# Expert phase of the MoE: step order, weight-slot schedule and the placement of the extra-rows step

A Trainium2 kernel in raw Bass, reviewed for correctness before it was run.

## The reference

~~~python
import jax, jax.numpy as jnp
from jax import lax
import numpy as np
D_MODEL = 1024
BATCH = 1
SEQ = 512
DEPTH = 1
CONV_WIDTH = 512
CONV_KERNEL = 31
N_HEADS = 8
HEAD_K = 64
HEAD_V = 64
KEY_DIM = N_HEADS * HEAD_K
VAL_DIM = N_HEADS * HEAD_V
SHORT_CONV = 4
CHUNK = 64
N_GROUPS = 4
EXPERTS_PER_GROUP = 8
N_EXPERTS = N_GROUPS * EXPERTS_PER_GROUP
TOP_K = 2
D_EXPERT = 256
EPS = 1e-6
IN_SPLITS = (2 * CONV_WIDTH, KEY_DIM, KEY_DIM, VAL_DIM, VAL_DIM, N_HEADS, N_HEADS, D_MODEL, D_MODEL)
D_IN = 2 * CONV_WIDTH + 2 * KEY_DIM + 2 * VAL_DIM + 2 * N_HEADS + 2 * D_MODEL
kernel_name = 'hybrid_conformer_gdn_hiermoe'
def split_cols(z, sizes):
    offs = [int(o) for o in np.cumsum(sizes)[:-1]]
    return jnp.split(z, offs, axis=-1)
def rms_norm(x, gain):
    x32 = x.astype(jnp.float32)
    y = x32 * lax.rsqrt(jnp.mean(x32 * x32, axis=-1, keepdims=True) + EPS)
    return (y * gain.astype(jnp.float32)).astype(x.dtype)
def layer_norm(x, gain, bias):
    x32 = x.astype(jnp.float32)
    mu = jnp.mean(x32, axis=-1, keepdims=True)
    xc = x32 - mu
    y = xc * lax.rsqrt(jnp.mean(xc * xc, axis=-1, keepdims=True) + EPS)
    return (y * gain.astype(jnp.float32) + bias.astype(jnp.float32)).astype(x.dtype)
def l2_normalize(x):
    x32 = x.astype(jnp.float32)
    return x32 * lax.rsqrt(jnp.sum(x32 * x32, axis=-1, keepdims=True) + EPS)
def causal_depthwise_conv(x, w):
    k, c = w.shape
    return lax.conv_general_dilated(
        x, w.reshape(k, 1, c).astype(x.dtype), window_strides=(1,),
        padding=((k - 1, 0),), dimension_numbers=('NWC', 'WIO', 'NWC'),
        feature_group_count=c)
def to_chunks(t):
    b, t_len, h, d = t.shape
    return t.reshape(b, t_len // CHUNK, CHUNK, h, d).transpose(1, 0, 3, 2, 4)
def gated_delta_rule(q, k, v, beta, g):
    b, t_len, h, dk = q.shape
    dv = v.shape[-1]
    qc, kc, vc = to_chunks(q), to_chunks(k), to_chunks(v)
    bc = to_chunks(beta[..., None])[..., 0]
    gcum = jnp.cumsum(to_chunks(g[..., None])[..., 0], axis=-1)
    causal = jnp.tril(jnp.ones((CHUNK, CHUNK), dtype=bool))
    strict = jnp.tril(jnp.ones((CHUNK, CHUNK), dtype=bool), -1)
    decay = jnp.exp(jnp.where(causal, gcum[..., :, None] - gcum[..., None, :], -jnp.inf))
    kk = jnp.einsum('nbhid,nbhjd->nbhij', kc, kc)
    lower = jnp.where(strict, bc[..., :, None] * kk * decay, 0.0)
    eye = jnp.eye(CHUNK, dtype=jnp.float32)
    rhs = jnp.concatenate([vc * bc[..., None], kc * (bc * jnp.exp(gcum))[..., None]], axis=-1)
    sol = lax.linalg.triangular_solve(lower + eye, rhs, left_side=True, lower=True, unit_diagonal=True)
    u, w = sol[..., :dv], sol[..., dv:]
    qk = jnp.einsum('nbhid,nbhjd->nbhij', qc, kc) * decay
    q_dec = qc * jnp.exp(gcum)[..., None]
    k_dec = kc * jnp.exp(gcum[..., -1:] - gcum)[..., None]
    g_last = jnp.exp(gcum[..., -1])
    def step(state, xs):
        qk_i, q_i, k_i, u_i, w_i, gl = xs
        v_new = u_i - jnp.einsum('bhck,bhkv->bhcv', w_i, state)
        o = jnp.einsum('bhck,bhkv->bhcv', q_i, state) + jnp.einsum('bhij,bhjv->bhiv', qk_i, v_new)
        state = state * gl[..., None, None] + jnp.einsum('bhck,bhcv->bhkv', k_i, v_new)
        return state, o
    s0 = jnp.zeros((b, h, dk, dv), dtype=jnp.float32)
    _, o = lax.scan(step, s0, (qk, q_dec, k_dec, u, w, g_last))
    return o.transpose(1, 0, 3, 2, 4).reshape(b, t_len, h, dv)
def hybrid_mixer(h, w_in, conv_dw_w, conv_dw_b, conv_ln_gain, conv_ln_bias, w_conv_out,
                 gdn_conv_w, gdn_a_log, gdn_dt_bias, gdn_norm_gain, w_gdn_out, w_out):
    bsz, t_len, _ = h.shape
    z = h @ w_in
    c_in, q, k, v, zg, b_raw, a_raw, gate_c, gate_d = split_cols(z, IN_SPLITS)
    u = c_in[..., :CONV_WIDTH] * jax.nn.sigmoid(c_in[..., CONV_WIDTH:])
    u = causal_depthwise_conv(u, conv_dw_w) + conv_dw_b.astype(u.dtype)
    u = jax.nn.silu(layer_norm(u, conv_ln_gain, conv_ln_bias))
    y_conv = u @ w_conv_out
    qkv = jax.nn.silu(causal_depthwise_conv(jnp.concatenate([q, k, v], axis=-1), gdn_conv_w))
    q, k, v = split_cols(qkv, (KEY_DIM, KEY_DIM, VAL_DIM))
    q = l2_normalize(q.reshape(bsz, t_len, N_HEADS, HEAD_K)) * (HEAD_K ** -0.5)
    k = l2_normalize(k.reshape(bsz, t_len, N_HEADS, HEAD_K))
    v = v.reshape(bsz, t_len, N_HEADS, HEAD_V).astype(jnp.float32)
    beta = jax.nn.sigmoid(b_raw.astype(jnp.float32))
    g = -jnp.exp(gdn_a_log.astype(jnp.float32)) * jax.nn.softplus(
        a_raw.astype(jnp.float32) + gdn_dt_bias.astype(jnp.float32))
    o = gated_delta_rule(q, k, v, beta, g)
    o = rms_norm(o, gdn_norm_gain) * jax.nn.silu(zg.reshape(bsz, t_len, N_HEADS, HEAD_V).astype(jnp.float32))
    y_delta = o.reshape(bsz, t_len, VAL_DIM).astype(h.dtype) @ w_gdn_out
    y = jax.nn.sigmoid(gate_c) * y_conv + jax.nn.sigmoid(gate_d) * y_delta
    return y @ w_out
def hierarchical_moe(h, w_router_group, b_router_group, w_router_expert, b_router_expert,
                     w_expert_gate, w_expert_up, w_expert_down):
    bsz, t_len, d = h.shape
    t = h.reshape(-1, d)
    n_tok = t.shape[0]
    group_p = jax.nn.softmax((t @ w_router_group).astype(jnp.float32) + b_router_group.astype(jnp.float32), axis=-1)
    gp, gi = lax.top_k(group_p, 1)
    exp_logits = ((t @ w_router_expert).astype(jnp.float32) + b_router_expert.astype(jnp.float32)
                  ).reshape(n_tok, N_GROUPS, EXPERTS_PER_GROUP)
    sel = jnp.take_along_axis(exp_logits, gi[:, :, None], axis=1)[:, 0]
    ep = jax.nn.softmax(sel, axis=-1)
    ev, ei = lax.top_k(ep, TOP_K)
    ev = ev / jnp.sum(ev, axis=-1, keepdims=True)
    weights = gp * ev
    expert_id = gi * EXPERTS_PER_GROUP + ei
    combine = jnp.sum(jax.nn.one_hot(expert_id, N_EXPERTS, dtype=jnp.float32) * weights[..., None], axis=1)
    combine = combine.astype(t.dtype)
    out = jnp.zeros_like(t)
    for e in range(N_EXPERTS):
        hid = jax.nn.silu(t @ w_expert_gate[e]) * (t @ w_expert_up[e])
        out = out + combine[:, e:e + 1] * (hid @ w_expert_down[e])
    return out.reshape(bsz, t_len, d)
def setup_inputs(seed: int = 0) -> dict:
    key = jax.random.key(seed)
    ks = jax.random.split(key, 24)
    L = DEPTH
    def nrm(k, shape, scale):
        return jax.random.normal(k, shape, dtype=jnp.float32) * scale
    def gain(k, shape):
        return 1.0 + 0.01 * jax.random.normal(k, shape, dtype=jnp.float32)
    dt = jnp.exp(jax.random.uniform(ks[12], (L, N_HEADS), minval=np.log(1e-3), maxval=np.log(1e-1)))
    return {
        'x': nrm(ks[0], (BATCH, SEQ, D_MODEL), 1.0),
        'norm_mix_gain': gain(ks[1], (L, D_MODEL)),
        'w_in': nrm(ks[2], (L, D_MODEL, D_IN), D_MODEL ** -0.5),
        'conv_dw_w': nrm(ks[3], (L, CONV_KERNEL, CONV_WIDTH), CONV_KERNEL ** -0.5),
        'conv_dw_b': nrm(ks[4], (L, CONV_WIDTH), 0.01),
        'conv_ln_gain': gain(ks[5], (L, CONV_WIDTH)),
        'conv_ln_bias': nrm(ks[6], (L, CONV_WIDTH), 0.01),
        'w_conv_out': nrm(ks[7], (L, CONV_WIDTH, D_MODEL), CONV_WIDTH ** -0.5),
        'gdn_conv_w': nrm(ks[8], (L, SHORT_CONV, 2 * KEY_DIM + VAL_DIM), SHORT_CONV ** -0.5),
        'gdn_a_log': jnp.log(jax.random.uniform(ks[9], (L, N_HEADS), minval=1.0, maxval=16.0)),
        'gdn_dt_bias': jnp.log(jnp.expm1(dt)),
        'gdn_norm_gain': gain(ks[10], (L, HEAD_V)),
        'w_gdn_out': nrm(ks[11], (L, VAL_DIM, D_MODEL), VAL_DIM ** -0.5),
        'w_out': nrm(ks[13], (L, D_MODEL, D_MODEL), D_MODEL ** -0.5),
        'norm_ffn_gain': gain(ks[14], (L, D_MODEL)),
        'w_router_group': nrm(ks[15], (L, D_MODEL, N_GROUPS), D_MODEL ** -0.5),
        'b_router_group': nrm(ks[16], (L, N_GROUPS), 0.01),
        'w_router_expert': nrm(ks[17], (L, D_MODEL, N_EXPERTS), D_MODEL ** -0.5),
        'b_router_expert': nrm(ks[18], (L, N_EXPERTS), 0.01),
        'w_expert_gate': nrm(ks[19], (L, N_EXPERTS, D_MODEL, D_EXPERT), D_MODEL ** -0.5),
        'w_expert_up': nrm(ks[20], (L, N_EXPERTS, D_MODEL, D_EXPERT), D_MODEL ** -0.5),
        'w_expert_down': nrm(ks[21], (L, N_EXPERTS, D_EXPERT, D_MODEL), D_EXPERT ** -0.5),
        'final_norm_gain': gain(ks[22], (D_MODEL,)),
    }
def reference(x, norm_mix_gain, w_in, conv_dw_w, conv_dw_b, conv_ln_gain, conv_ln_bias, w_conv_out,
              gdn_conv_w, gdn_a_log, gdn_dt_bias, gdn_norm_gain, w_gdn_out, w_out,
              norm_ffn_gain, w_router_group, b_router_group, w_router_expert, b_router_expert,
              w_expert_gate, w_expert_up, w_expert_down, final_norm_gain):
    for l in range(DEPTH):
        h = rms_norm(x, norm_mix_gain[l])
        x = x + hybrid_mixer(h, w_in[l], conv_dw_w[l], conv_dw_b[l], conv_ln_gain[l], conv_ln_bias[l],
                             w_conv_out[l], gdn_conv_w[l], gdn_a_log[l], gdn_dt_bias[l], gdn_norm_gain[l],
                             w_gdn_out[l], w_out[l])
        h = rms_norm(x, norm_ffn_gain[l])
        x = x + hierarchical_moe(h, w_router_group[l], b_router_group[l], w_router_expert[l],
                                 b_router_expert[l], w_expert_gate[l], w_expert_up[l], w_expert_down[l])
    return rms_norm(x, final_norm_gain)
_drawn_inputs = setup_inputs
def setup_inputs(seed=0):
    import zlib
    import numpy as np
    out = dict(_drawn_inputs(seed))
    spreads = {}
    factors = {'norm_mix_gain': 3.958,
     'conv_dw_b': 3.702,
     'conv_ln_gain': 5.928,
     'conv_ln_bias': 6.505,
     'gdn_norm_gain': 3.866,
     'norm_ffn_gain': 3.301,
     'b_router_group': 5.264,
     'b_router_expert': 3.43,
     'final_norm_gain': 5.655}
    for name, (base, spread) in spreads.items():
        noise = np.random.default_rng([zlib.crc32(name.encode()), seed]).standard_normal(out[name].shape)
        drawn = base * np.exp(spread * noise) if base else spread * noise
        out[name] = __import__('jax').numpy.asarray(drawn.astype(out[name].dtype))
    for name, factor in factors.items():
        out[name] = (out[name] * factor).astype(out[name].dtype)
    return out
~~~

## The kernel before

This version passed the check below.

Parts that the change does not touch are left out, as marked.

~~~python
from contextlib import ExitStack
import concourse.bass as bass
from concourse import mybir
F32 = mybir.dt.float32
FR = mybir.dt.float32r
I32 = mybir.dt.int32
ACT = mybir.ActivationFunctionType
ALU = mybir.AluOpType
AX = mybir.AxisListType
P = 128
EPS = 1e-6
NEG = -1e30
class Signals:
    def __init__(self, nc, ctx):
        self.nc, self.ctx, self.sems, self.count = nc, ctx, {}, {}
    def __getitem__(self, name):
        if name not in self.sems:
            self.sems[name] = self.ctx.enter_context(self.nc.semaphore(name))
        return self.sems[name]
    def tell(self, ins, name, by=1):
        ins.then_inc(self[name], by)
        self.count[name] = self.count.get(name, 0) + by
        return self.count[name]
def hybrid_layer(nc, a, out, h2_rows, y_rows, h2T_keep, CAP):
    _, T, D = a["x"].shape
    KT = D // P
    NT = T // P
    CW = a["w_conv_out"].shape[1]
    TAPS = a["conv_dw_w"].shape[1]
    CF = CW // P
    H = a["gdn_a_log"].shape[1]
    VD = a["w_gdn_out"].shape[1]
    DK = VD // H
    NP = H // 2
    ST = a["gdn_conv_w"].shape[1]
    NG = a["w_router_group"].shape[2]
    NE = a["w_router_expert"].shape[2]
    EG = NE // NG
    DE = a["w_expert_gate"].shape[3]
    JE = DE // P
    HALF = 512
    NH2 = D // HALF
    WSLOT = KT * HALF
    ESLOT = 3 * KT * DE
    NFIX = 6
    WIDE = (8, 13, 18, 23)
    NARROW = 64
    REST = CAP - NARROW
    NW = NFIX + len(WIDE)
    NPAIR = (NE - NW) // 2
    NSLOT = 6
    HOME = (5, 2, 3, 0, 4, 1)
    EXTRA = NE
    BROAD = WIDE + (EXTRA,)
    GRP = 4
    HG = GRP * (T // P)
    SB = 16
    NB = P // SB
    HP = P // 2
    NR = NG + NE
    NZ = 2 * T // P
    NO_ROW = 4096.0
    C_CONV, C_Q = 0, 2 * CW
    C_K, C_V, C_ZG = C_Q + VD, C_Q + 2 * VD, C_Q + 3 * VD
    C_AB = C_Q + 4 * VD
    C_GC, C_GD = C_AB + 2 * H, C_AB + 2 * H + D
    with ExitStack() as ctx:
        S = Signals(nc, ctx)
# ... lines 69 to 73 left out
        ARENA = 52800
        row_idx = ctx.enter_context(nc.sbuf_tensor("row_idx", [P, 2, NE], I32))
        row_half = ctx.enter_context(nc.sbuf_tensor("row_half", [P, NE], I32))
        order_i = ctx.enter_context(nc.sbuf_tensor("order_i", [1, NE], I32))
        flag_i = ctx.enter_context(nc.sbuf_tensor("flag_i", [1, 1], I32))
# ... lines 79 to 91 left out
        R_HT = take(KT * T)
        R_RING = take(3 * WSLOT)
        R_SIG = take(2 * KT * T)
        R_EXP = take(0)
        R_QK = take(2 * NP * T)
        R_VTOK = take(NT * VD)
        R_KDEC = take(NT * VD)
        R_QKT = take(H * T)
        R_U = take(H * T)
        R_ZG = take(NT * VD)
        assert top[0] - R_RING >= 6 * ESLOT
        R_UP = take(CF * (T + TAPS - 1))
        R_ACC = take(CF * T)
        R_TMP = take(4 * T)
        def parts(name, off, *shape, dt=FR):
# ... lines 107 to 109 left out
            with ExitStack() as below:
                if off > 0:
                    below.enter_context(nc.sbuf_tensor(f"{name}_below", [P, off], F32))
                v = below.enter_context(nc.sbuf_tensor(name, [P, n], dt))[:, :]
# ... lines 114 to 117 left out
        WP = KT * P
        NSL = 4
# ... lines 120 to 124 left out
        BP = CF * P
# ... lines 126 to 137 left out
        arena = ctx.enter_context(nc.sbuf_tensor("arena", [P, ARENA], F32))
# ... lines 139 to 144 left out
        MT = at(R_SIG, H, NT, P)
# ... lines 146 to 156 left out
        U = at(R_U, H, NT, P)
        zgT = at(R_ZG, NP, T)
        NSTG = 2
# ... lines 160 to 177 left out
        R_MASK = take(7 * P + 24)
# ... lines 179 to 181 left out
        R_REC = R_MASK + P + NB + SB
# ... lines 183 to 193 left out
        SC = NT * H
# ... lines 195 to 205 left out
        EPART = KT * DE
        slot_at = [R_RING + i * ESLOT for i in range(NSLOT)]
        wgu = [at(o, 2, KT, DE) for o in slot_at]
        wg, wu = ([w[:, i, :, :] for w in wgu] for i in range(2))
        wd = [at(o + 2 * EPART, JE, D) for o in slot_at]
        assert slot_at[-1] + ESLOT <= R_ZG and EPART == JE * D
        R_Y = R_ZG
        ysb = [at(R_Y + i * D, D) for i in range(2)]
        R_S2 = R_RING + 2 * WSLOT
        assert R_Y + 2 * D <= R_UP
        gain2 = at(R_S2, D)
        gain3 = at(slot_at[HOME[2]], D)
        wr = at(R_S2 + 2 * D, KT, NR)
        NL = 64
        wr_wide = [at(R_S2 + 2 * D + k * NR, NL) for k in range(KT)]
        o2 = R_S2 + 2 * D + KT * NR + NL - NR
        assert o2 + D <= R_RING + 3 * WSLOT
        R_HE = (R_UP + 3 * D, R_MASK)
        heT_x = at(R_MASK + D, KT, REST)
        heT = [at(o, KT, CAP) for o in R_HE]
        heT_p = [at(o, KT, 2 * NARROW) for o in R_HE]
        NHS = 3
        hs = [at(R_UP + i * D, D) for i in range(NHS)]
        h2T = at(R_RING + WSLOT, KT, T)
        h2T_all = at(slot_at[5], KT, T)
        h2 = at(R_UP, NT, D)
        rt = R_TMP
        NRT = NT * NE
# ... lines 234 to 242 left out
        R_SORT = R_Y + 2 * NT * CAP + 4 * NRT
# ... lines 244 to 258 left out
        assert e0 == R_E0 and o2 == R_O2 and 2 * DE <= 5 * NRT
        hidT = at(R_E0, JE, CAP)
        hidT_n = at(R_E0, JE, NARROW)
        hidT_x = at(R_E0, JE, REST)
        sil, hid = at(rt, DE), at(rt + DE, DE)
        assert e0 + JE * CAP <= rt + 4 * T, (e0 + JE * CAP - rt)
        KH = KT // 2
        osil = at(slot_at[1], T)
        h2f = at(slot_at[4], NT, D)
        ohid = at(R_UP, JE, T)
        zero = at(R_ZG, D)
        gath = [at(R_EXP + 2 * c * D, 2, D) for c in range(NT)]
        bank = [ctx.enter_context(nc.psum_tensor(f"bank{i}", [P, 512], F32))[:, :] for i in range(8)]
        steps = [0, EXTRA] + list(range(1, NE))
        NSTEP = len(steps)
        step_of = {s: i for i, s in enumerate(steps)}
        def outs(i):
            return i + 1 + sum(s in BROAD for s in steps[:i + 1])
        def rows_of(s):
            return CAP if s in WIDE else REST if s == EXTRA else NARROW
        def slot_of(s):
            return HOME[s % NSLOT]
        groups = [(0, 1), (EXTRA,), (2, 3), (4, 5)]
        col_of = {s: HOME[s] for s in range(NFIX)}
        col_of[EXTRA] = NFIX // 2
        idx_col = {g: HOME[groups[g][0]] - NFIX // 2 for g in (0, 2, 3)}
        idx_col[1] = NFIX // 2
        for s in range(NFIX, NE):
            if s in WIDE:
                col_of[s] = idx_col[len(groups)] = NFIX + WIDE.index(s)
                groups.append((s,))
            elif groups[-1][0] in WIDE or len(groups[-1]) == 2:
                col_of[s] = idx_col[len(groups)] = NW + sum(g[0] >= NFIX and len(g) == 2 for g in groups)
                groups.append((s,))
            else:
                col_of[s] = col_of[s - 1] + NPAIR
                groups[-1] += (s,)
        group_of = {s: g for g, members in enumerate(groups) for s in members}
        assert sorted(col_of[s] for s in range(NE) if s >= NFIX) == list(range(NFIX, NE))
        ring_of = {g: g - (g > 1) for g in range(len(groups)) if g != 1}
        in_ring = {r: g for g, r in ring_of.items()}
        def size_of(g):
            return sum(rows_of(s) for s in groups[g])
        def bc(ap, shape):
            return ap.to_broadcast(shape)
        def heads(v):
            return v.rearrange("p (h d) -> p h d", h=H)
        def per_head(s, c):
            return bc(s[:, c, :].unsqueeze(2), [P, H, DK])
        jobs = {}
        dw_bank = [6, 7]
        win = a["w_in"][0].rearrange("(p k) n -> p k n", k=KT)
        chunks = [("glu0", None), ("glu1", None), ("k", win[:, :, C_K:C_K + VD]), ("q", win[:, :, C_Q:C_Q + VD]),
                  ("v", win[:, :, C_V:C_V + VD]),
                  ("gd0", win[:, :, C_GD:C_GD + HALF]), ("gd1", win[:, :, C_GD + HALF:C_GD + D]),
                  ("zg", win[:, :, C_ZG:C_ZG + VD]),
                  ("gc0", win[:, :, C_GC:C_GC + HALF]), ("gc1", win[:, :, C_GC + HALF:C_GC + D]),
                  ("wco", a["w_conv_out"][0].rearrange("(f p) n -> p f n", p=P)),
                  ("wgo", a["w_gdn_out"][0].rearrange("(f p) n -> p f n", p=P)),
                  ("wo0", a["w_out"][0].rearrange("(k p) n -> p k n", p=P)[:, :, 0:HALF]),
                  ("wo1", a["w_out"][0].rearrange("(k p) n -> p k n", p=P)[:, :, HALF:D])]
        cidx = {n: i for i, (n, _) in enumerate(chunks)}
        NWIN = cidx["wco"]
        NPC = WSLOT // WP
        place, arrived = {}, {}
        for n in range(NWIN):
            loads = 16 * (n // 2 + 1) + (16 if n >= cidx["glu0"] else 0)
            place[n], arrived[n] = R_RING + (n % 2) * WSLOT, (f"ld_w{n % 2}", loads)
        place[cidx["wco"]], arrived[cidx["wco"]] = R_RING, ("ld_w0", 16 * (NWIN // 2 + 2))
        place[cidx["wgo"]], arrived[cidx["wgo"]] = R_RING + WSLOT, ("ld_w1", 16 * (NWIN // 2 + 2))
        place[cidx["wo0"]], arrived[cidx["wo0"]] = R_RING, ("ld_w0", 16 * (NWIN // 2 + 3))
        place[cidx["wo1"]], arrived[cidx["wo1"]] = R_U, ("ld_w2", 16)
        FIRST_GATE = cidx["gd0"] * NPC
        def pslot(s):
            return s % NSL if s < FIRST_GATE else s % 2
        def raw(s):
            w = at(place[s // NPC], KT, HALF)
            i = s % NPC
            return w[:, :, i * P:(i + 1) * P]
        def as_raw(v, s):
            return v.rearrange("p (k n) -> p k n", n=P)
        LAST_PIECE = NWIN * NPC - 1
# ... lines 341 to 345 left out
        def slot_user(s):
            if s < NSL:
                return None
            return s - NSL if s < FIRST_GATE else (s - 4 if s < FIRST_GATE + 2 else s - 2)
        block = ctx.enter_context(nc.Block())
        @block.tensor
        def _(pe):
            used = [None] * 8
            order = list(range(8))
            held = []
            def begin(name, freed_by, b=None):
                if b is None:
                    b = next(i for i in order if i not in held)
# ... lines 359 to 380 left out
            NS = TAPS + 3
# ... lines 382 to 532 left out
            def join_X(hh, s):
                for h in hh:
# ... lines 535 to 539 left out
                    for c in range(NT):
                        for lo in range(0, P, 2 * s):
                            J, I = slice(lo, lo + s), slice(lo + s, lo + 2 * s)
# ... lines 543 to 545 left out
            def join_D(hh, s):
                for h in hh:
# ... lines 548 to 552 left out
                    for c in range(NT):
                        for lo in range(0, P, 2 * s):
                            J, I = slice(lo, lo + s), slice(lo + s, lo + 2 * s)
                            ins = pe.matmul(b[J, c * P + lo + s:c * P + lo + 2 * s], Xm[I, q, c, J], U[I, h, c, I],
                                            start=True, stop=True)
                        if s < HP:
                            J, I = slice(0, s), slice(s, 2 * s)
                            ins = pe.matmul(b[I, c * P:c * P + s], U[I, h, c, I], Xm[I, q, c, J], start=True, stop=True)
                    end(ins, ("D", h, s), "D_mm")
            NPR = SB // 2
# ... lines 563 to 777 left out
            end(ins, "rows", "route_mm")
            b = begin("order", ("sorted", 2), 5)
            wait(pe, "perm_ready", 2)
            pe.matmul(b[0:1, 0:NE], e_col[0:NE, :], perm[0:NE, :], start=True, stop=True)
# ... lines 782 to 787 left out
            end(ins, "rows_e", "route_mm")
            b = begin("sorted", ("sorted", 8), 7)
            wait(pe, "perm_ready", 5)
            for q in range(2):
# ... lines 792 to 796 left out
            for q in range(2):
                ins = pe.matmul(b[0:CAP, (2 + q) * NE:(3 + q) * NE], rows_e[0:NE, q, :], perm[0:NE, :], start=True,
                                stop=True)
            end(ins, "sorted", "route_mm")
            for b in range(5):
                wait(pe, *used[b])
            def ex_tr(g):
                n = size_of(g)
                wait(pe, f"ld_h{g % NHS}", 16 * (g // NHS + 1))
                wait(pe, "heT", g)
                for k in range(KT):
                    ins = pe.transpose(bank[k // KH][:, (k % KH) * n:(k % KH + 1) * n],
                                       hs[g % NHS][0:n, :].rearrange("p (q k) -> p k q", k=KT)[:, k, :], ident[0:n, 0:n])
                ins.then_inc(S["ex_tr"], 1)
            extra_at = [None]
            def weights(s):
                if s != EXTRA:
                    return wgu[slot_of(s)], wd[slot_of(s)]
                big = arena[:, bass.ds(extra_at[0] * ESLOT + R_RING, ESLOT)]
                return (big[:, 0:2 * EPART].rearrange("p (i k n) -> p i k n", i=2, k=KT),
                        big[:, 2 * EPART:3 * EPART].rearrange("p (m n) -> p m n", m=JE))
            def ex_gu(i):
                s = steps[i]
                g = group_of[s]
                wait(pe, "heT", g + 1)
                if s == EXTRA:
                    for j in range(NSLOT):
                        wait(pe, f"ld_g{j}", 32)
                    wait(pe, "sorted", 1)
                    extra_at[0] = pe.value_load(order_i[0:1, 0:1], min_val=0, max_val=NFIX - 1)
                else:
                    wait(pe, f"ld_g{slot_of(s)}", 32 * (s // NSLOT + 1))
                wait(pe, "ex_hid", i - 1)
                o = bank[2 + i % 2]
                n = rows_of(s)
                w = weights(s)[0]
                lo = NARROW * groups[g].index(s)
                for k in range(KT):
                    if s in BROAD:
                        x = heT_x if s == EXTRA else heT[ring_of[g] % 2]
                        ins = pe.matmul(o[0:n, :], x[:, k, :], w[:, :, k, :], start=(k == 0), stop=(k == KT - 1))
                        continue
                    for t in range(2):
                        ins = pe.matmul(o[t * NARROW:(t + 1) * NARROW, 0:DE],
                                        heT_p[ring_of[g] % 2][:, k, lo:lo + NARROW], w[:, 1 - t, k, :],
                                        start=(k == 0), stop=(k == KT - 1))
                ins.then_inc(S["ex_gu"], 1)
            def ex_ht(i):
                n = rows_of(steps[i])
                wait(pe, "ex_hid", i + 1)
                wait(pe, "hidT", i)
                for m in range(JE):
                    ins = pe.transpose(bank[4][:, m * n:(m + 1) * n],
                                       hid[0:n, :].rearrange("p (q m) -> p m q", m=JE)[:, m, :], ident[0:n, 0:n])
                ins.then_inc(S["ex_ht"], 1)
            def ex_dn(i):
                s = steps[i]
                wait(pe, "hidT", i + 1)
                if s == EXTRA:
                    for j in range(NSLOT):
                        wait(pe, f"ld_d{j}", 16)
                else:
                    wait(pe, f"ld_d{slot_of(s)}", 16 * (s // NSLOT + 1))
                if s in BROAD or (i > 0 and steps[i - 1] in BROAD):
                    wait(pe, "ex_y", outs(i - 1))
                elif i > 1:
                    wait(pe, "ex_y", outs(i - 2))
                n, w = rows_of(s), weights(s)[1]
                if s in BROAD:
                    for hf in range(NH2):
                        for m in range(JE):
                            ins = pe.matmul(bank[6 + hf][0:n, :], (hidT_x if s == EXTRA else hidT)[:, m, :],
                                            w[:, m, hf * HALF:(hf + 1) * HALF], start=(m == 0), stop=(m == JE - 1))
                        ins.then_inc(S["ex_d"], 1)
                else:
                    for m in range(JE):
                        for hf in range(NH2):
                            ins = pe.matmul(bank[6 + i % 2][hf * NARROW:(hf + 1) * NARROW, :], hidT_n[:, m, :],
                                            w[:, m, hf * HALF:(hf + 1) * HALF], start=(m == 0), stop=(m == JE - 1))
                    ins.then_inc(S["ex_d"], 1)
            ex_tr(0)
            for i, s in enumerate(steps):
                g = group_of[s]
                ex_gu(i)
                if s == groups[g][0] and g + 1 < len(groups):
                    ex_tr(g + 1)
                if i == 0:
# ... lines 884 to 895 left out
            wait(pe, "ex_y", outs(NSTEP - 1))
            fv = pe.value_load(flag_i[0:1, 0:1], min_val=0, max_val=2 * T)
            with pe.If(fv > 0):
                wait(pe, "ov_h2", 16)
                for k in range(KT):
                    for c in range(NT):
                        ins = pe.transpose(bank[k][:, c * P:(c + 1) * P],
                                           h2f[:, c, :].rearrange("p (q k) -> p k q", k=KT)[:, k, :], ident)
                    ins.then_inc(S["h2T_again"], 1)
                wait(pe, "h2T_ready", 2 * NT - 1 + KT)
                with pe.Fori(0, NE) as e:
                    wait(pe, "ov_ld", 48 * e + 48)
                    for m in range(JE):
                        pe.wait_ge(S["ov_hid"], e * JE + m + 1)
                        for w, bk in ((wg, 0), (wu, 1)):
                            for k in range(KT):
                                ins = pe.matmul(bank[bk][:], w[0][:, k, m * P:(m + 1) * P], h2T_all[:, k, :],
                                                start=(k == 0), stop=(k == KT - 1))
                            ins.then_inc(S["ex_gu"], 1)
                    for c in range(NT):
                        for hf in range(NH2):
                            if c == 0 and hf == 0:
                                pe.wait_ge(S["ov_hid"], e * JE + JE + 1)
                            pe.wait_ge(S["ov_acc"], e * 2 * NT + c * NH2 + hf + 1)
                            for m in range(JE):
                                ins = pe.matmul(bank[2][:], ohid[:, m, c * P:(c + 1) * P],
                                                wd[0][:, m, hf * HALF:(hf + 1) * HALF], start=(m == 0),
                                                stop=(m == JE - 1))
                            ins.then_inc(S["ex_d"], 1)
        def ready(eng, name):
            b, fam, n = jobs[name]
            wait(eng, fam, n)
            return bank[b]
        @block.sync
        def _(sp):
            xv = a["x"][0].rearrange("(c p) d -> c p d", p=P)
# ... lines 932 to 939 left out
            def load(n):
                src = chunks[n][1]
                if src is None:
                    w = at(place[n], KT, 2, 2, P)
                    for side in range(2):
# ... lines 945 to 954 left out
            load(1)
            zeros = list(range(NZ))
            wait(sp, "consts", 7)
            spilled = [0]
# ... lines 959 to 986 left out
            for c in range(NT):
                sp.dma_start(x1[:, c, :], xv[c]).then_inc(S[f"ld_x{c}"], 16)
            wge = a["w_expert_gate"][0].rearrange("e (p k) n -> e p k n", k=KT)
            wue = a["w_expert_up"][0].rearrange("e (p k) n -> e p k n", k=KT)
            wde = a["w_expert_down"][0].rearrange("e (p m) n -> e p m n", m=JE)
            def expert_gu(s, e, parts=(0, 1)):
                j = slot_of(s)
                for i in parts:
                    sp.dma_start((wg, wu)[i][j], (wge, wue)[i][e]).then_inc(S[f"ld_g{j}"], 16)
            def expert_dn(s, e):
                j = slot_of(s)
                sp.dma_start(wd[j], wde[e]).then_inc(S[f"ld_d{j}"], 16)
            fixed = {e: HOME.index(e) for e in range(NFIX)}
            expert_dn(fixed[2], 2)
            expert_gu(fixed[3], 3, (0,))
# ... lines 1002 to 1016 left out
            expert_gu(fixed[5], 5, (0,))
            expert_gu(fixed[2], 2)
            wait(sp, "h2_ready", NT + 1)
            sp.dma_start(h2_rows[(NT - 1) * P:NT * P, :], h2[:, NT - 1, :]).then_inc(S["st_h2"], 16)
            expert_gu(fixed[0], 0)
            expert_gu(fixed[4], 4)
            expert_dn(fixed[4], 4)
            wait(sp, *jobs["logits"][1:])
            expert_dn(fixed[0], 0)
            expert_gu(fixed[1], 1)
            expert_dn(fixed[1], 1)
            wait(sp, "sorted", 1)
            for s in range(NFIX, NE):
                e = sp.value_load(order_i[0:1, col_of[s]:col_of[s] + 1], min_val=0, max_val=NE - 1)
                i = max(step_of[s - NSLOT], step_of[EXTRA])
                wait(sp, "ex_gu", i + 1)
                expert_gu(s, e)
                wait(sp, "ex_d", outs(i))
                expert_dn(s, e)
            wait(sp, "ex_gu", step_of[26] + 1)
            sp.dma_start(gain3, a["final_norm_gain"].partition_broadcast(P)).then_inc(S["ld_part2"], 16)
            wait(sp, "flag_ready", 1)
            fv = sp.value_load(flag_i[0:1, 0:1], min_val=0, max_val=2 * T)
            with sp.If(fv > 0):
                wait(sp, "ex_d", outs(NSTEP - 1))
                sp.dma_start(h2f, h2_rows.rearrange("(c p) d -> p c d", p=P)).then_inc(S["ov_h2"], 16)
                with sp.Fori(0, NE) as e:
                    sp.wait_ge(S["ov_shift"], 2 * e + 1)
                    sp.dma_start(wg[0], a["w_expert_gate"][0].rearrange("e (p k) n -> e p k n", k=KT)[e]).then_inc(S["ov_ld"], 16)
                    sp.dma_start(wu[0], a["w_expert_up"][0].rearrange("e (p k) n -> e p k n", k=KT)[e]).then_inc(S["ov_ld"], 16)
                    sp.dma_start(wd[0], a["w_expert_down"][0].rearrange("e (m p) n -> e p m n", p=P)[e]).then_inc(S["ov_ld"], 16)
            wait(sp, "st_y0", 16 * ((NSTEP + 1) // 2))
            wait(sp, "st_y1", 16 * ((NSTEP + 0) // 2))
            wait(sp, "ex_d", outs(NSTEP - 1))
            wait(sp, "ov_over", 1)
            for c in range(NT):
                sp.dma_start(gath[c], y_rows.rearrange("(r c p) d -> c p r d", r=2, p=P)[c]).then_inc(S[f"ld_x{c}"], 16)
            ov = out[0].rearrange("(c p) d -> c p d", p=P)
            for c in range(NT):
                wait(sp, "out_ready", c + 1)
# ... lines 1057 to 1059 left out
        def _(gp):
# ... lines 1061 to 1136 left out
            for i in range(CF):
# ... lines 1138 to 1140 left out
                if i % 2 == 1:
                    lo_next(2 if i == 1 else len(todo))
            for i in range(2 * KT):
                gp.wait_ge(S["b_hi"], i + 1)
# ... lines 1145 to 1165 left out
            link(gp.iota(tie_row, [[-1, NE]], NE - 1, 0, allow_small_or_imprecise_dtypes=True))
            gp.iota(tie_row[:, 0:NFIX], [[-1, NFIX]], first, 0, allow_small_or_imprecise_dtypes=True)\
                .then_inc(S["rconst"], 1)
            link(gp.iota(tie_col, [[0, 1]], NE - 1, -1, allow_small_or_imprecise_dtypes=True))
            link(gp.iota(rank, [[0, 1]], first, -1, allow_small_or_imprecise_dtypes=True))
            link(sel(tie_col, tie_col, [[0, 1]], -NFIX, 1))
            link(sel(rank, rank, [[0, 1]], NFIX - 1, -1))
            gp.tensor_tensor(tie_col, tie_col, rank, ALU.add).then_inc(S["rconst"], 1)
            gp.wait_ge(S["idx_ready"], 2)
            gp.wait_ge(S["st_h2"], 16 * NT)
            gp.wait_ge(S["zeroed"], 16 * NZ)
            def gather(g):
                n = size_of(g)
                if g >= NHS:
                    wait(gp, "ex_tr", g - NHS + 1)
                if g == 1:
                    wait(gp, "sorted", 4)
                if g == group_of[NFIX]:
                    wait(gp, "sorted", 7)
                col = idx_col[g]
                gp.indirect_dma_start(out=hs[g % NHS][0:n, :], out_offset=None, in_=h2_rows,
                                      in_offset=bass.IndirectOffsetOnAxis(ap=row_idx[0:n, 0, col:col + 1], axis=0),
                                      bounds_check=T - 1, oob_is_err=False).then_inc(S[f"ld_h{g % NHS}"], 16)
            y_half = y_rows.rearrange("r (h n) -> (r h) n", h=NH2)
            def scatter(i):
                s = steps[i]
                gp.wait_ge(S["ex_y"], outs(i))
                if i == 0:
                    wait(gp, "sorted", 8)
                col, n = col_of[s], rows_of(s)
                if s in BROAD:
                    gp.indirect_dma_start(out=y_rows, in_=ysb[i % 2][0:n, :], in_offset=None,
                                          out_offset=bass.IndirectOffsetOnAxis(ap=row_idx[0:n, 1, col:col + 1], axis=0),
                                          bounds_check=2 * T - 1, oob_is_err=False).then_inc(S[f"st_y{i % 2}"], 16)
                else:
                    gp.indirect_dma_start(out=y_half, in_=ysb[i % 2][:, 0:HALF], in_offset=None,
                                          out_offset=bass.IndirectOffsetOnAxis(ap=row_half[:, col:col + 1], axis=0),
                                          bounds_check=2 * NH2 * T - 1, oob_is_err=False).then_inc(S[f"st_y{i % 2}"], 16)
            for g in range(NHS):
                gather(g)
            for i, s in enumerate(steps):
                g = group_of[s]
                if s == groups[g][0] and g + NHS < len(groups):
                    gather(g + NHS)
                if i > 0:
# ... lines 1211 to 1213 left out
        def _(act):
# ... lines 1215 to 1362 left out
            def join_X(hh, s):
                for h in hh:
                    src = chunks_of(ready(act, ("X", h, s)))
                    for lo in range(0, P, 2 * s):
                        J, I = slice(lo, lo + s), slice(lo + s, lo + 2 * s)
# ... lines 1368 to 1370 left out
            def join_T(hh, s):
                for h in hh:
                    src = chunks_of(ready(act, ("D", h, s)))
                    J, I = slice(0, s), slice(s, 2 * s)
# ... lines 1375 to 1455 left out
            def wo_high(hf, q):
                wait(act, *arrived[cidx[f"wo{hf}"]])
                ks = slice(2 * q, 2 * q + 2)
                act.activation(wo_hi[hf][q // 2][:, 2 * (q % 2):2 * (q % 2) + 2, :],
                               at(place[cidx[f"wo{hf}"]], KT, HALF)[:, ks, :], ACT.Copy).then_inc(S["w_hi"], 1)
            def y_high(m):
                act.wait_ge(S["y_ready"], m + 1)
# ... lines 1463 to 1511 left out
            def heT_copy(g):
                wait(act, "ex_tr", g + 1)
                if g in ring_of and ring_of[g] >= 2:
                    wait(act, "ex_gu", step_of[groups[in_ring[ring_of[g] - 2]][-1]] + 1)
                n = size_of(g)
                dst = heT_x if g not in ring_of else (heT if n == CAP else heT_p)[ring_of[g] % 2]
# ... lines 1518 to 1537 left out
            def ex_y(i):
# ... lines 1539 to 1545 left out
                else:
                    wait(act, "ex_d", outs(i))
                    act.activation(ysb[i % 2][:, 0:HALF], bank[6 + i % 2][:], ACT.Copy).then_inc(S["ex_y"], 1)
            heT_copy(0)
            act.wait_ge(S["route_dif"], 3)
            act.wait_ge(S["sorted"], 9)
            for i, s in enumerate(steps):
                g = group_of[s]
# ... lines 1554 to 1562 left out
            with act.If(fv > 0):
                for k in range(KT):
                    act.wait_ge(S["h2T_again"], k + 1)
                    act.activation(h2T_all[:, k, :], bank[k][:], ACT.Copy).then_inc(S["h2T_ready"], 1)
                with act.Fori(0, NE) as e:
                    for m in range(JE):
                        act.wait_ge(S["ex_gu"], 2 * (e * JE + m) + NSTEP + 1)
                        act.wait_ge(S["ov_hid"], e * JE + m + 1)
                        act.activation(osil, bank[0][:], ACT.Silu).then_inc(S["ex_sil"], 1)
            for c in range(NT):
                act.wait_ge(S["x2_ready"], c + 1)
# ... lines 1574 to 1580 left out
        def _(v):
# ... lines 1582 to 1586 left out
            TT, TS, STT = v.tensor_tensor, v.tensor_scalar, v.scalar_tensor_tensor
            link(v.memset(epsb, EPS))
            v.memset(epsb64, EPS * DK).then_inc(S["eps_ready"], 1)
            for c in range(NT):
                v.wait_ge(S["norms"], c + 1)
                link(v.reciprocal(sm["r1"][:, c:c + 1], sm["ss1"][:, c:c + 1]))
                TS(xs[:, c, :], xs[:, c, :], sm["r1"][:, c:c + 1], None, ALU.mult).then_inc(S["xs_ready"], 1)
            v.wait_ge(S["ld_small"], 96)
            for k in range(KT):
# ... lines 1596 to 1605 left out
            NS = TAPS + 3
# ... lines 1607 to 1708 left out
            def own_blocks(grp):
# ... lines 1710 to 1712 left out
                for b in range(NB):
# ... lines 1714 to 1716 left out
                    else:
                        ins = STT(out=own_acc if b < NB - 1 else own[0], in0=blk_b, scalar=blk[:, b:b + 1], in1=own_acc,
                                  op0=ALU.mult, op1=ALU.add)
                        link(ins) if b < NB - 1 else ins.then_inc(S["own_ready"], 1)
            def recursion(grp, between=None):
                inv = inv_c[0]
                prod = bank[jobs["ss"][0]][:, HG * SB:2 * HG * SB].rearrange("p (a s) -> p a s", s=SB)
# ... lines 1724 to 1741 left out
            def join_U(hh, s):
                for h in hh:
                    src = ready(v, ("D", h, s)).rearrange("p (c n) -> p c n", c=NT)
                    for lo in range(0, P, 2 * s):
                        J, I = slice(lo, lo + s), slice(lo + s, lo + 2 * s)
# ... lines 1747 to 1951 left out
            link(v.tensor_reduce(rank[0:NE, :], above[0:NE, :], AX.X, ALU.add))
            TS(perm[0:NE, :], rank_row[0:NE, 0:NE], rank[0:NE, :], None, ALU.is_equal).then_inc(S["perm_ready"], 1)
            TS(on_diag[0:NE, :], ident[0:NE, 0:NE], rank[0:NE, :], None, ALU.mult).then_inc(S["perm_ready"], 1)
            def row_index(codes_of, tmp):
                link(TS(tmp, codes_of, 0.0, NO_ROW, ALU.is_equal, ALU.mult))
# ... lines 1957 to 1963 left out
            row_index(o[low, 0, 0:NFIX], ridx[low, 0, 0:NFIX])
            v.tensor_copy(row_idx[low, 0, 0:NF2], ridx[low, 0, NF2:NFIX]).then_inc(S["idx_ready"], 1)
            v.tensor_copy(row_idx[high, 0, 0:NF2], ridx[low, 0, 0:NF2]).then_inc(S["idx_ready"], 1)
            v.tensor_copy(rows_r[0:CAP, :, :], o).then_inc(S["perm_ready"], 1)
            src = ready(v, "order")
            v.tensor_copy(order_i[0:1, :], src[0:1, 0:NE]).then_inc(S["sorted"], 1)
            v.tensor_copy(rank_of, src[:, NE:2 * NE]).then_inc(S["sorted"], 1)
            src = ready(v, "rows_e")
            o = src[0:NE, 0:2 * CAP].rearrange("p (a b) -> p a b", a=2)
# ... lines 1973 to 1978 left out
            link(TS(tmp, tmp, half_col, None, ALU.add))
            v.tensor_copy(row_half[:, 0:NFIX], tmp).then_inc(S["sorted"], 1)
            src = ready(v, "sorted")
            tmp = ridx[0:REST, :, NFIX:NFIX + 1]
            row_index(src[0:REST, 4 * NE:4 * NE + 2].rearrange("p (a b) -> p a b", a=2), tmp)
            v.tensor_copy(row_idx[0:REST, :, NF2:NF2 + 1], tmp).then_inc(S["sorted"], 1)
            o = src[0:CAP, 2 * NE:4 * NE].rearrange("p (a b) -> p a b", a=2)[:, :, NFIX:NW]
            tmp = ridx[0:CAP, :, NFIX + 1:NW + 1]
            row_index(o, tmp)
            v.tensor_copy(row_idx[0:CAP, :, NFIX:NW], tmp).then_inc(S["sorted"], 1)
            tmp = rows_r[:, 0, NW:NE]
            row_index(src[:, NW:NE], tmp)
            for i, members in enumerate((low, high)):
                v.tensor_copy(row_idx[members, 0, NW:NW + NPAIR], rows_r[members, 0, NW + i * NPAIR:NW + (i + 1) * NPAIR])\
                    .then_inc(S["sorted"], 1)
            tmp = rows_r[:, 1, NW:NE]
            half_index(src[:, NE + NW:2 * NE], tmp)
            link(TS(tmp, tmp, half_col, None, ALU.add))
            v.tensor_copy(row_half[:, NW:NE], tmp).then_inc(S["sorted"], 1)
            rest = float(REST)
            TS(wide_row, rank_of, float(NW), rest, ALU.is_lt, ALU.mult).then_inc(S["sorted"], 1)
            for limit, op, by in ((float(NFIX), ALU.is_lt, -rest), (0.0, ALU.is_equal, rest)):
                link(TS(above, rank_of, limit, by, op, ALU.mult))
                v.wait_ge(S["sorted"], 9)
                link(TT(wide_row, wide_row, above, ALU.add))
            for r, oh in enumerate((oh1, oh2)):
# ... lines 2005 to 2038 left out
            with v.If(fv > 0):
# ... lines 2040 to 2045 left out
                with v.Fori(0, NE) as e:
                    for m in range(JE):
                        v.wait_ge(S["ex_gu"], 2 * (e * JE + m) + NSTEP + 2)
                        v.wait_ge(S["ex_sil"], e * JE + m + NSTEP + 1)
                        TT(ohid[:, m, :], osil, bank[1][:], ALU.mult).then_inc(S["ov_hid"], 1)
                    for c in range(NT):
                        for hf in range(NH2):
# ... lines 2053 to 2080 left out
_INS = ['x', 'norm_mix_gain', 'w_in', 'conv_dw_w', 'conv_dw_b', 'conv_ln_gain', 'conv_ln_bias', 'w_conv_out',
# ... lines 2082 to 2084 left out
CAP = 96
def kernel(**inputs):
# ... lines 2087 to 2091 left out
    for name in _INS:
        v = np.ascontiguousarray(inputs[name])
        arrays[f"in_{name}_dram"] = v
        args[name] = nc.dram_tensor(f"in_{name}_dram", v.shape, mybir.dt.from_np(v.dtype), kind="ExternalInput").ap()
    shape = inputs["x"].shape
    out = nc.dram_tensor("out_0_dram", shape, F32, kind="ExternalOutput").ap()
    h2_rows = nc.dram_tensor("h2_rows", (shape[1], shape[2]), F32, kind="Internal").ap()
    y_rows = nc.dram_tensor("y_rows", (2 * shape[1], shape[2]), F32, kind="Internal").ap()
    h2T_keep = nc.dram_tensor("h2T_keep", (P, shape[2] // P * shape[1]), F32, kind="Internal").ap()
# ... lines 2101 to 2104 left out
~~~

## The change

The step that handles the overflow rows of the busiest resident expert moves from second place to just after the six resident experts. It becomes an ordinary trip of the six-slot weight ring: SP reads the expert number from `order_i[0]` and loads that expert's weights again, so TensorE needs no register-addressed weights and no wait on all six slots. Slots and load counts now follow the step index, and the final gain and the overflow loop take slots that match the new rotation. SP also holds back the last resident expert's weights until the first token gather has landed.

~~~diff
--- before.py
+++ after.py
@@ -213,9 +213,9 @@
         ysb = [at(R_Y + i * D, D) for i in range(2)]
         R_S2 = R_RING + 2 * WSLOT
         assert R_Y + 2 * D <= R_UP
         gain2 = at(R_S2, D)
-        gain3 = at(slot_at[HOME[2]], D)
+        gain3 = at(slot_at[HOME[3]], D)
         wr = at(R_S2 + 2 * D, KT, NR)
         NL = 64
         wr_wide = [at(R_S2 + 2 * D + k * NR, NL) for k in range(KT)]
         o2 = R_S2 + 2 * D + KT * NR + NL - NR
@@ -268,35 +268,38 @@
         ohid = at(R_UP, JE, T)
         zero = at(R_ZG, D)
         gath = [at(R_EXP + 2 * c * D, 2, D) for c in range(NT)]
         bank = [ctx.enter_context(nc.psum_tensor(f"bank{i}", [P, 512], F32))[:, :] for i in range(8)]
-        steps = [0, EXTRA] + list(range(1, NE))
+        steps = list(range(NFIX)) + [EXTRA] + list(range(NFIX, NE))
         NSTEP = len(steps)
         step_of = {s: i for i, s in enumerate(steps)}
         def outs(i):
             return i + 1 + sum(s in BROAD for s in steps[:i + 1])
         def rows_of(s):
             return CAP if s in WIDE else REST if s == EXTRA else NARROW
         def slot_of(s):
-            return HOME[s % NSLOT]
-        groups = [(0, 1), (EXTRA,), (2, 3), (4, 5)]
+            return HOME[step_of[s] % NSLOT]
+        def nth_load(s):
+            return step_of[s] // NSLOT + 1
+        groups = [(0, 1), (2, 3), (4, 5), (EXTRA,)]
+        XG = 3
         col_of = {s: HOME[s] for s in range(NFIX)}
         col_of[EXTRA] = NFIX // 2
-        idx_col = {g: HOME[groups[g][0]] - NFIX // 2 for g in (0, 2, 3)}
-        idx_col[1] = NFIX // 2
+        idx_col = {g: HOME[groups[g][0]] - NFIX // 2 for g in range(XG)}
+        idx_col[XG] = NFIX // 2
         for s in range(NFIX, NE):
             if s in WIDE:
                 col_of[s] = idx_col[len(groups)] = NFIX + WIDE.index(s)
                 groups.append((s,))
-            elif groups[-1][0] in WIDE or len(groups[-1]) == 2:
+            elif groups[-1][0] in BROAD or len(groups[-1]) == 2:
                 col_of[s] = idx_col[len(groups)] = NW + sum(g[0] >= NFIX and len(g) == 2 for g in groups)
                 groups.append((s,))
             else:
                 col_of[s] = col_of[s - 1] + NPAIR
                 groups[-1] += (s,)
         group_of = {s: g for g, members in enumerate(groups) for s in members}
         assert sorted(col_of[s] for s in range(NE) if s >= NFIX) == list(range(NFIX, NE))
-        ring_of = {g: g - (g > 1) for g in range(len(groups)) if g != 1}
+        ring_of = {g: g - (g > XG) for g in range(len(groups)) if g != XG}
         in_ring = {r: g for g, r in ring_of.items()}
         def size_of(g):
             return sum(rows_of(s) for s in groups[g])
         def bc(ap, shape):
@@ -807,30 +810,17 @@
                 for k in range(KT):
                     ins = pe.transpose(bank[k // KH][:, (k % KH) * n:(k % KH + 1) * n],
                                        hs[g % NHS][0:n, :].rearrange("p (q k) -> p k q", k=KT)[:, k, :], ident[0:n, 0:n])
                 ins.then_inc(S["ex_tr"], 1)
-            extra_at = [None]
-            def weights(s):
-                if s != EXTRA:
-                    return wgu[slot_of(s)], wd[slot_of(s)]
-                big = arena[:, bass.ds(extra_at[0] * ESLOT + R_RING, ESLOT)]
-                return (big[:, 0:2 * EPART].rearrange("p (i k n) -> p i k n", i=2, k=KT),
-                        big[:, 2 * EPART:3 * EPART].rearrange("p (m n) -> p m n", m=JE))
             def ex_gu(i):
                 s = steps[i]
                 g = group_of[s]
                 wait(pe, "heT", g + 1)
-                if s == EXTRA:
-                    for j in range(NSLOT):
-                        wait(pe, f"ld_g{j}", 32)
-                    wait(pe, "sorted", 1)
-                    extra_at[0] = pe.value_load(order_i[0:1, 0:1], min_val=0, max_val=NFIX - 1)
-                else:
-                    wait(pe, f"ld_g{slot_of(s)}", 32 * (s // NSLOT + 1))
+                wait(pe, f"ld_g{slot_of(s)}", 32 * nth_load(s))
                 wait(pe, "ex_hid", i - 1)
                 o = bank[2 + i % 2]
                 n = rows_of(s)
-                w = weights(s)[0]
+                w = wgu[slot_of(s)]
                 lo = NARROW * groups[g].index(s)
                 for k in range(KT):
                     if s in BROAD:
                         x = heT_x if s == EXTRA else heT[ring_of[g] % 2]
@@ -851,18 +841,14 @@
                 ins.then_inc(S["ex_ht"], 1)
             def ex_dn(i):
                 s = steps[i]
                 wait(pe, "hidT", i + 1)
-                if s == EXTRA:
-                    for j in range(NSLOT):
-                        wait(pe, f"ld_d{j}", 16)
-                else:
-                    wait(pe, f"ld_d{slot_of(s)}", 16 * (s // NSLOT + 1))
+                wait(pe, f"ld_d{slot_of(s)}", 16 * nth_load(s))
                 if s in BROAD or (i > 0 and steps[i - 1] in BROAD):
                     wait(pe, "ex_y", outs(i - 1))
                 elif i > 1:
                     wait(pe, "ex_y", outs(i - 2))
-                n, w = rows_of(s), weights(s)[1]
+                n, w = rows_of(s), wd[slot_of(s)]
                 if s in BROAD:
                     for hf in range(NH2):
                         for m in range(JE):
                             ins = pe.matmul(bank[6 + hf][0:n, :], (hidT_x if s == EXTRA else hidT)[:, m, :],
@@ -908,9 +894,9 @@
                     for m in range(JE):
                         pe.wait_ge(S["ov_hid"], e * JE + m + 1)
                         for w, bk in ((wg, 0), (wu, 1)):
                             for k in range(KT):
-                                ins = pe.matmul(bank[bk][:], w[0][:, k, m * P:(m + 1) * P], h2T_all[:, k, :],
+                                ins = pe.matmul(bank[bk][:], w[2][:, k, m * P:(m + 1) * P], h2T_all[:, k, :],
                                                 start=(k == 0), stop=(k == KT - 1))
                             ins.then_inc(S["ex_gu"], 1)
                     for c in range(NT):
                         for hf in range(NH2):
@@ -918,9 +904,9 @@
                                 pe.wait_ge(S["ov_hid"], e * JE + JE + 1)
                             pe.wait_ge(S["ov_acc"], e * 2 * NT + c * NH2 + hf + 1)
                             for m in range(JE):
                                 ins = pe.matmul(bank[2][:], ohid[:, m, c * P:(c + 1) * P],
-                                                wd[0][:, m, hf * HALF:(hf + 1) * HALF], start=(m == 0),
+                                                wd[2][:, m, hf * HALF:(hf + 1) * HALF], start=(m == 0),
                                                 stop=(m == JE - 1))
                             ins.then_inc(S["ex_d"], 1)
         def ready(eng, name):
             b, fam, n = jobs[name]
@@ -1022,14 +1008,16 @@
             expert_gu(fixed[4], 4)
             expert_dn(fixed[4], 4)
             wait(sp, *jobs["logits"][1:])
             expert_dn(fixed[0], 0)
+            wait(sp, "ld_h0", 16)
             expert_gu(fixed[1], 1)
             expert_dn(fixed[1], 1)
             wait(sp, "sorted", 1)
-            for s in range(NFIX, NE):
-                e = sp.value_load(order_i[0:1, col_of[s]:col_of[s] + 1], min_val=0, max_val=NE - 1)
-                i = max(step_of[s - NSLOT], step_of[EXTRA])
+            for s in steps[NFIX:]:
+                o = 0 if s == EXTRA else col_of[s]
+                e = sp.value_load(order_i[0:1, o:o + 1], min_val=0, max_val=NE - 1)
+                i = step_of[s] - NSLOT
                 wait(sp, "ex_gu", i + 1)
                 expert_gu(s, e)
                 wait(sp, "ex_d", outs(i))
                 expert_dn(s, e)
@@ -1041,11 +1029,11 @@
                 wait(sp, "ex_d", outs(NSTEP - 1))
                 sp.dma_start(h2f, h2_rows.rearrange("(c p) d -> p c d", p=P)).then_inc(S["ov_h2"], 16)
                 with sp.Fori(0, NE) as e:
                     sp.wait_ge(S["ov_shift"], 2 * e + 1)
-                    sp.dma_start(wg[0], a["w_expert_gate"][0].rearrange("e (p k) n -> e p k n", k=KT)[e]).then_inc(S["ov_ld"], 16)
-                    sp.dma_start(wu[0], a["w_expert_up"][0].rearrange("e (p k) n -> e p k n", k=KT)[e]).then_inc(S["ov_ld"], 16)
-                    sp.dma_start(wd[0], a["w_expert_down"][0].rearrange("e (m p) n -> e p m n", p=P)[e]).then_inc(S["ov_ld"], 16)
+                    sp.dma_start(wg[2], a["w_expert_gate"][0].rearrange("e (p k) n -> e p k n", k=KT)[e]).then_inc(S["ov_ld"], 16)
+                    sp.dma_start(wu[2], a["w_expert_up"][0].rearrange("e (p k) n -> e p k n", k=KT)[e]).then_inc(S["ov_ld"], 16)
+                    sp.dma_start(wd[2], a["w_expert_down"][0].rearrange("e (m p) n -> e p m n", p=P)[e]).then_inc(S["ov_ld"], 16)
             wait(sp, "st_y0", 16 * ((NSTEP + 1) // 2))
             wait(sp, "st_y1", 16 * ((NSTEP + 0) // 2))
             wait(sp, "ex_d", outs(NSTEP - 1))
             wait(sp, "ov_over", 1)
@@ -1177,9 +1165,9 @@
             def gather(g):
                 n = size_of(g)
                 if g >= NHS:
                     wait(gp, "ex_tr", g - NHS + 1)
-                if g == 1:
+                if g == XG:
                     wait(gp, "sorted", 4)
                 if g == group_of[NFIX]:
                     wait(gp, "sorted", 7)
                 col = idx_col[g]
~~~

## The check

The check is the build for the chip, then a run in the instruction-level simulator with its race detector on. The run must end, and the outputs must be finite and agree with the reference within bounds. The ways it can end:

A. it passes
B. a data race: two accesses to the same memory (SBUF, PSUM or DRAM) that nothing orders, a PSUM bank conflict among them
C. a semaphore race: a wait that different increments can meet, or an increment or clear that is not ordered with a wait and can change what the wait sees
D. deadlock or hang: instructions wait on each other for ever, whether the build finds the cycle, the simulator stops, or the run times out
E. NaN or inf turns up in an output or on the way
F. wrong values: finite, but they differ from the reference by more than the check allows
G. a read of memory that was never written or still holds another tile's data, or an access out of bounds
H. the build refuses the kernel: no space, an operand or instruction that the hardware rules do not allow, or a check of the builder such as low-precision accumulation
I. the chip stops the program with an error

## The review, before the run

**Schedule.** `steps` is now 0..5, EXTRA, 6..31, with `NSTEP` still 33. `step_of` is s for s < 6, 6 for EXTRA and s+1 for the rest. The groups are (0,1), (2,3), (4,5), (EXTRA), (6,7), (8), and so on, in the same order as the steps. The test `groups[-1][0] in BROAD` opens a fresh pair at s=6. EXTRA has length 1, so the pair counter still starts at `NW`. There are 11 pairs, and `col_of` for s ≥ 6 is unchanged.

**Weight slots.**
- Step t uses `HOME[t % 6]`. SP reloads that slot after `ex_gu` ≥ t-6+1 for gate/up and after `ex_d` ≥ `outs(t-6)` for down, which are exactly the slot's previous reader.
- EXTRA (t=6) goes to slot 5, freed by step 0. s=6 (t=7) goes to slot 2, freed by step 1.
- Each load adds 32 to `ld_g` and 16 to `ld_d`, and PE waits for `32 * nth_load(s)` and `16 * nth_load(s)`. A second load cannot start before PE has waited for the first, so no foreign increment can meet a wait.
- Resident experts still land in the slot of their own number, since `step_of[s] = s` there.

**EXTRA's weights.** `order_i[0:1, 0:1]` is read on SP after `sorted` ≥ 1. It is the same value PE used to address slots with, and resident expert e sat in slot e. The DRAM layout is the one used for every expert, so the values agree.

**New SP wait.** `wait(sp, "ld_h0", 16)` needs gather 0, which needs `idx_ready`, `st_h2` and `zeroed`. The last `h2_rows` store stands earlier in SP's program, and no zeroing store is visible after the new wait. Gather 3 also increments `ld_h0`, but it waits for `ex_tr` ≥ 1, which follows the first 16. There is no cycle.

**Gathers.** `idx_col` gives 2, 0, 1 for the three pairs and 3 for EXTRA. Columns 0..2 are complete at `idx_ready` 2. Column 3 is guarded by `if g == XG: wait(gp, "sorted", 4)`, and later columns by 7. `hs[0]` is reused by gather 3 only after `ex_tr` 1.

**heT buffers.** `ring_of` skips group 3. `heT_x` starts at `R_MASK + D`, just past the 1024 columns of `heT_p[1]`. Copy 4 (ring 3) waits for `ex_gu` ≥ 4, and copy 5 (ring 4) for `ex_gu` ≥ 6. Both match the last reader.

**PSUM.** Step 1 is now narrow and takes bank 7 without an `ex_y` wait. Bank 7 was the sort bank, read by VectorE until `sorted` 8. ScalarE waits for `sorted` 9 before its step loop, and step 1's `hidT` depends on that loop, so the bank is free. The two halves of a narrow output lie in different quadrants, so, as the Trainium skill's "PSUM — Partial Sum Buffer" says of zero regions, their start flags do not clear each other. Around BROAD steps, `outs(i - 1)` still covers both banks.

**gain3 and overflow.** The load waits for step 27, whose slot is `HOME[3]` = 0. No later step uses slot 0 (28..32 have residues 4, 5, 0, 1, 2). Relative to `R_RING`, gain3 is 0..1024 and `gath` is 20480..28672. Overflow weights are in slot 2 (12288..18432), `osil` at 6144, `h2f` at 24576 and `h2T_all` at 30720. None overlap.

**Least trust.** The first full pair copy into `heT_p[1]` at `R_MASK` now comes one step earlier, waiting only for `ex_tr` 2. PE issues that before its `if i == 0:` block, whose body is not shown. An operand of that block inside the first 1024 columns of `R_MASK` would be overwritten unordered. ScalarE has by then waited for `route_dif` 3 and `sorted` 9, so mask readers for the sort are finished, and the region's name and size point to mixer masks and recursion scratch. Likewise `hs[1]` and `hs[2]` fill before `sorted` 4. That space held `h2`, whose stores are awaited, and the visible sort scratch starts at `R_Y`.

Chances: A 82%, B 8%, C 1%, D 3%, E 1%, F 2%, G 1%, H 2%, I 0%.

Forecast: A

## The result

The version passed the check. It also gave the right result on a Trainium2 chip.

## Which parts matter

Each of these was run through the same check:

- the change without its part at lines 811 to 832 (from `extra_at = [None]`) of the kernel before: failed with a data race ("RaceCondition: Single-core race (core 0) / READ(arena) without proper synchronization with prior op WRITE(arena) that updates ld_g5 to 64, but this READ only waited on ld_g5 >= 32. The prior op is SDMA packets on HWDGE queue of SP (qSPDynamicHW) engines 0,1,2,3,4,5,6,7,8,9,10,11,12,13,14,15 (#78 on engine 0). / Prior Instruction I-4243 :  SP DMACopy out=[dt.float32@arena_set+36864:[[52800, 128], [1, 2048]], R64[SP_bcreg0_lo:SP_bcreg0_hi]] in=[dt.float32@in_w_expert_up_dram_set:R[SP_tmp_4240][[2048, 128], [1, 2048]], R64[SP_bcreg0_lo:SP_bcreg0_hi]] queue=")
- the change without its part at lines 1029 to 1181 (from `for s in range(NFIX, NE):`) of the kernel before: deadlocked ("DeadlockException: Deadlock detected! / simulate(): machine quiescent with 5 timeline(s) still parked — deadlock: /   core 0 I-2979: parked on SemWait { wait: SyncWait { sync_type: semaphore, id: 187, ant_name: Some("ld_g5"), wait_mode: sem_ge_imm, wait_value: Some(64), wait_reg: None }, receive_overhead_ns: 12 }")

## Why

The change holds because the extra step became an ordinary trip of the ring, and TensorE and SP both count by step index.

**Slot 5, the extra step's weights.** `step_of[EXTRA]` is 6, so `slot_of` gives `HOME[0]` = 5 and `nth_load` gives 2. Step 0 uses the first load, 32 on `ld_g5`. SP reloads the slot with `i = step_of[s] - NSLOT` = 0, after `wait(sp, "ex_gu", i + 1)`. TensorE reads it after `wait(pe, f"ld_g{slot_of(s)}", 32 * nth_load(s))`, which is 64.

The run without the TensorE part at lines 811 to 832 shows what that wait does. The old code waited for 32 on every `ld_g` and then read a slot chosen by register. The tool reported a read that "only waited on ld_g5 >= 32" against a write that "updates ld_g5 to 64". Only step 0 and the extra step can have waited for 32 on that semaphore. SP orders its reload after step 0's read, so the reader is the extra step. The write in the message starts at column 36864 of `arena`, the up weights of slot 5, and a data race needs the same memory, so its register had selected slot 5.

**SP's loop.** The run without the part from `for s in range(NFIX, NE):` deadlocked. In SP's code the first trip is s=6, where the old `i = max(step_of[s - NSLOT], step_of[EXTRA])` is now max(0, 6) = 6. SP therefore waits for `ex_gu` 7 before it loads anything in this loop.

The seventh increment comes from TensorE's step 6, the extra step, which first needs `ld_g5` at 64. The old loop has no trip for EXTRA. Its next load into slot 5 is s=11 (step 12), five trips after the one where SP stands. The tool names the wait on `ld_g5` for 64. That SP is among the other parked timelines follows from the code.

**Later reloads.** For step 12, SP waits for `ex_gu` 7 and `ex_d` 8, since `outs(6)` counts two increments for the extra step. That is the last reader of slot 5. Counting loads with the old `s // NSLOT + 1` would give 64 for s=11 instead of 96, so the wait would pass on the extra step's weights (not run alone).

**gain3.** It loads after `step_of[26] + 1` = 28, and step 27 uses `HOME[3]` = slot 0. Steps 28 to 32 use slots 4, 1, 5, 2 and 3. Left in `HOME[2]` = slot 3, it would land on step 32's gate weights, whose load SP had already issued, with nothing to order TensorE's read of them first (not run). Moving the overflow loop to slot 2 keeps its loads off `gain3`.

**Gather of the extra rows.** Column 3 is written before `sorted` 4, and `if g == XG:` waits for that. With the old `g == 1`, GpSimd would wait for `sorted` 4 already before gather 1, so gather 3, later in its program, would still be covered, but gathers 1 and 2 would be held back needlessly. That line lay in the part whose removal deadlocked, so no run isolates it.

**Reuse that comes earlier.** `hs[1]`, `hs[2]` and the first pair in `heT_p[1]` are filled sooner, and step 1 now uses bank 7 alone. The race detector was on and the version passed, so these accesses were ordered in that run.

**Not settled.** No run isolates the new `wait(sp, "ld_h0", 16)`, so its effect is unknown beyond the fact that it does not deadlock. Nothing printed shows whether `fv > 0` held, so the moved overflow weights may not have been exercised.

## On a chip

The version also gave the right result on a Trainium2 chip, so for those inputs the values hold there too, though a right result does not prove that every access is ordered; nothing shown says whether the chip run took the overflow branch. Gate and up loads share one `ld_g` semaphore, and the Trainium skill's "DMA: Bandwidth & Descriptors" warns that DMAs in flight on one semaphore can fill each other's partial counts. Here, by the code, TensorE waits for the full 32 of each pair, and the next pair starts only after that slot's read.

## The review in hindsight

The forecast was right. The deciding step was the weight-slot count: "SP reloads that slot after `ex_gu` ≥ t-6+1 for gate/up and after `ex_d` ≥ `outs(t-6)` for down, which are exactly the slot's previous reader", together with TensorE's `32 * nth_load(s)`. The two runs with a part left out each undid one of these, one on each engine.

The place it trusted least, the earlier write to `heT_p[1]` at `R_MASK`, turned out clean. The doubt was fair, because the block after `if i == 0:` is left out, and the review did not let it outweigh the counts. Its check of `gain3` against steps 28 to 32 was done with numbers and stands. Its "None overlap" does not hold for `gath` and `h2f`, which share columns 24576 to 28672 as they did before the change; `wait(sp, "ov_over", 1)` stands before the `gath` loads.

The review did not ask what happens when only one side of the renumbering changes. The old SP line with `max(step_of[s - NSLOT], step_of[EXTRA])` would have shown the cycle by the same arithmetic. That is a missing illustration and did not affect the forecast.

## What to carry to other kernels

When a step moves within a slot ring, recompute slot, load count and release point from the same index on both the loading and the consuming engine. The two runs here show both failures: a consumer left on the old count raced with the reload, and a loader left on the old list of trips and the old release point deadlocked. Take the moved step and the first reuse of its slot, and write the semaphore values out on each side.
